# A change to a kernel

A Trainium2 kernel in Tile. Each change is traced through the code before it is run; then its result is given, and at the end why.

## The inputs

From the reference program:

~~~python
D_MODEL = 1024
BATCH = 1
SEQ = 512
DEPTH = 1
D_MIX = D_MODEL
HEAD_DIM = 64
ATTN_WIDTH = D_MIX // 2
CONV_WIDTH = D_MIX - ATTN_WIDTH
N_HEADS = ATTN_WIDTH // HEAD_DIM
N_KV_HEADS = 2
GQA_GROUP = N_HEADS // N_KV_HEADS
KV_WIDTH = N_KV_HEADS * HEAD_DIM
N_CONV_GROUPS = CONV_WIDTH // HEAD_DIM
WINDOW = 128
CONV_K = 3
IN_WIDTH = ATTN_WIDTH + 2 * KV_WIDTH + 3 * CONV_WIDTH
N_KEYS = 128
N_EXPERTS = N_KEYS * N_KEYS
PEER_HEADS = 8
PEER_TOPK = 16
D_KEY = 256
D_HALF = D_KEY // 2
PEER_CHUNK = 128
EPS = 1e-6
NEG = -1e30
DEPTH_2 = 2
N_MIXERS = 2
MLA_HEADS = 8
MLA_Q_LORA = 256
MLA_KV_LORA = 256
MLA_NOPE = 128
MLA_ROPE = 64
MLA_V = 128
ROPE_THETA = 10000.0
Q_BLOCK = 128
HGRN_HEADS = 8
HGRN_DK = D_MODEL // HGRN_HEADS
HGRN_DV = D_MODEL // HGRN_HEADS
HGRN_CHUNK = 64
D_FF = ((8 * D_MODEL // 3 + 255) // 256) * 256
D_PLE = 256
LN_EPS = 1e-5
RMS_EPS = 1e-6
DEEPNORM_ALPHA = (2 * DEPTH_2) ** 0.25
DEEPNORM_BETA = (8 * DEPTH_2) ** -0.25
_drawn_inputs = setup_inputs
def setup_inputs(seed=0):
    out = dict(first_inputs(seed))
    for name, value in second_inputs(seed + 1).items():
        if name != "x":
            out[name + "_2"] = value
    return out
def setup_inputs(seed=0):
    import zlib
    import numpy as np
    out = dict(_drawn_inputs(seed))
    spreads = {}
    factors = {'norm1_g': 3.454,
     'b_in': 3.007,
     'attn_sinks': 8.0,
     'attn_out_g': 5.021,
     'conv_out_g': 5.349,
     'b_out': 4.044,
     'norm2_g': 4.016,
     'final_g': 3.237,
     'mla_q_norm_2': 8.0,
     'mla_kv_norm_2': 8.0,
     'hgrn_lb_logits_2': 8.0,
     'hgrn_out_norm_2': 5.839}
    for name, (base, spread) in spreads.items():
        noise = np.random.default_rng([zlib.crc32(name.encode()), seed]).standard_normal(out[name].shape)
        drawn = base * np.exp(spread * noise) if base else spread * noise
        out[name] = __import__('jax').numpy.asarray(drawn.astype(out[name].dtype))
    for name, factor in factors.items():
        out[name] = (out[name] * factor).astype(out[name].dtype)
    return out
~~~

## The kernel

This version passes the check below. Parts that the changes do not touch are left out, as marked.

~~~python
import itertools
import numpy as np
import concourse.bass as bass
import concourse.tile as tile
from concourse import mybir
from concourse.masks import make_identity
F32 = mybir.dt.float32
F16 = mybir.dt.float16
F32R = mybir.dt.float32r
I32 = mybir.dt.int32
U32 = mybir.dt.uint32
AF = mybir.ActivationFunctionType
ALU = mybir.AluOpType
AX = mybir.AxisListType
PSUM = bass.MemoryType.PSUM
DRAM = bass.MemoryType.DRAM
def _kn(w, ncol):
    K, N = w.shape
    return np.ascontiguousarray(
        w.reshape(K // 128, 128, N // ncol, ncol).transpose(2, 1, 0, 3)
    ).reshape(N // ncol, 128, K // 128 * ncol)
def _kh(w, kk):
    K, N = w.shape
    return np.ascontiguousarray(
        w.reshape(K // 128 // kk, kk, 128, N // 512, 512).transpose(3, 0, 2, 1, 4)
    ).reshape(N // 512, K // 128 // kk, 128, kk * 512)
_COLS = [
# ... lines 28 to 33 left out
_ROWS = ["gate1", "gate2", "b_out", "final_g", "ln_mix_g0", "ln_mix_b0", "ln_ffn_g0", "ln_ffn_b0",
         "ln_mix_g1", "ln_mix_b1", "ln_ffn_g1", "ln_ffn_b1"]
_LEVELS = (64, 32, 16, 8, 4, 2, 1)
_ALPHA = float(np.float32(4.0 ** 0.25))
_COLAT = {}
# ... lines 39 to 42 left out
_NCOLS = _n
_WIN_PERM = np.concatenate(
# ... lines 45 to 50 left out
def _layout(i):
    f = np.float32
    L = {}
    b_ada = i["b_ada"].reshape(6, 1024)
    vec = {
# ... lines 56 to 63 left out
        "inv_freq": np.tile((10000.0 ** (-np.arange(0, 64, 2) / 64.0)).astype(f), 4),
# ... lines 65 to 123 left out
    sq, tq = q, np.arange(128)[None, :]
# ... lines 125 to 130 left out
class _Kernel:
    def __init__(self, tc, a, dbg=None):
        self.tc, self.nc, self.a, self.dbg = tc, tc.nc, a, dbg or (lambda *x: None)
    def col(self, name, j=0, n=1):
        o = _COLAT[name][0] + j
        return self.cols[:, o:o + n]
    def bcast_row(self, pool, src, n, name, tag=None, bufs=1):
        t = pool.tile([128, n], F32, tag=tag or name, name=name, bufs=bufs)
        self.nc.sync.dma_start(t, bass.AP(tensor=src.tensor, offset=src.offset, ap=[[0, 128], [1, n]]))
        return t
    def brow(self, pool, name, bufs=5):
        return self.bcast_row(pool, self.a["rows"][_ROWS.index(name)], 1024, "brow", "b4", bufs)
    def split(self, full, h, l, eng="act"):
        nc = self.nc
        if eng == "act":
            nc.scalar.activation(h, full, AF.Copy)
        else:
            nc.vector.tensor_copy(h, full)
        nc.vector.tensor_tensor(l, full, h.bitcast(F32), ALU.subtract)
    def wload(self, src):
        n = src.shape[-1]
        raw = self.wpool.tile([128, n], F32, tag="raw", name="raw", bufs=4)
        self.nc.sync.dma_start(raw, src)
        wh = self.wpool.tile([128, n], F32R, tag="wh", name="wh", bufs=5)
        wl = self.wpool.tile([128, n], F32R, tag="wl", name="wl", bufs=5)
        self.split(raw, wh, wl)
        return wh, wl
    def mm3(self, out, A, B, first, last):
        nc = self.nc
        nc.tensor.matmul(out, A[0], B[0], start=first, stop=False)
        nc.tensor.matmul(out, A[0], B[1], start=False, stop=False)
        nc.tensor.matmul(out, A[1], B[0], start=False, stop=last)
    def gemm_fm(self, xs, chunks, consume):
        K = len(xs)
        for c, src in enumerate(chunks):
            wh, wl = self.wload(src)
            wh = wh.rearrange("p (k n) -> p k n", k=K)
            wl = wl.rearrange("p (k n) -> p k n", k=K)
            for m in range(wh.shape[2] // 128):
                ps = self.psa.tile([128, 512], F32, tag="a", name="psa")
                s = slice(m * 128, m * 128 + 128)
                for k in range(K):
                    self.mm3(ps, (wh[:, k, s], wl[:, k, s]), xs[k], k == 0, k == K - 1)
                consume(c * (wh.shape[2] // 128) + m, ps)
    def gemm_tm(self, xs, halves, consume):
        K = len(xs)
        for n, chunks in enumerate(halves):
            ws = []
            for src in chunks:
                wh, wl = self.wload(src)
                wh = wh.rearrange("p (k n) -> p k n", n=512)
                wl = wl.rearrange("p (k n) -> p k n", n=512)
                ws += [(wh[:, k, :], wl[:, k, :]) for k in range(wh.shape[1])]
            for t in range(4):
                ps = self.psv.tile([128, 512], F32, tag="v", name="psv")
                s = slice(t * 128, t * 128 + 128)
                for k in range(K):
                    self.mm3(ps, (xs[k][0][:, s], xs[k][1][:, s]), ws[k], k == 0, k == K - 1)
                consume(n, t, ps)
    def rstd(self, out, ss, scale, eps_tile):
        self.nc.scalar.activation(out, ss, AF.Sqrt, bias=eps_tile, scale=scale)
        self.nc.vector.reciprocal(out, out)
    def to_fm(self, xn, A, B, n=8):
        nc = self.nc
        xs = []
        for k in range(n):
            pt = self.pst.tile([128, 512], F32, tag="t", name="pt")
            for t in range(4):
                nc.tensor.transpose(pt[:, t * 128:(t + 1) * 128], xn[t][:, k * 128:(k + 1) * 128],
                                    self.ident)
            full = self.work.tile([128, 512], F32, tag="full", name="full", bufs=2)
            h = self.xpool.tile([128, 512], F32R, tag="xh", name="xh", bufs=8)
            l = self.xpool.tile([128, 512], F32R, tag="xl", name="xl", bufs=8)
            if A is None:
                nc.vector.tensor_copy(full, pt)
                nc.scalar.activation(h, pt, AF.Copy)
            elif B is None:
                nc.vector.tensor_scalar(full, pt, A[:, k:k + 1], None, ALU.mult)
                nc.scalar.activation(h, pt, AF.Copy, scale=A[:, k:k + 1])
            else:
                nc.vector.tensor_scalar(full, pt, A[:, k:k + 1], B[:, k:k + 1], ALU.mult, ALU.add)
                nc.scalar.activation(h, pt, AF.Identity, bias=B[:, k:k + 1], scale=A[:, k:k + 1])
            nc.vector.tensor_tensor(l, full, h.bitcast(F32), ALU.subtract)
            xs.append((h, l))
        return xs
    def rms_tokens(self, x, pool, d=1024, eps=None):
        nc = self.nc
        xn = []
        for t in range(4):
            j = self.work.tile([128, d], F32, tag="sq", name="sq", bufs=1)
            ss = self.small.tile([128, 1], F32, tag="ss", name="ss", bufs=4)
            nc.scalar.activation(j, x[t], AF.Square, accum_out=ss)
            r = self.small.tile([128, 1], F32, tag="r", name="r", bufs=4)
            self.rstd(r, ss, 1.0 / d, self.eps6)
            o = pool.tile([128, d], F32, tag="b4", name="xn", bufs=5)
            nc.vector.tensor_scalar(o, x[t], r, None, ALU.mult)
            xn.append(o)
        return xn
    def ada_acc(self, s, pool, bufs=5):
        nc = self.nc
        acc = pool.tile([128, 1024], F32, tag="b4", name="acc", bufs=bufs)
        for k in range(8):
            w = self.wpool.tile([128, 1024], F32, tag="raw", name="rawa", bufs=4)
            nc.sync.dma_start(w, self.a["w_ada"][s, k])
            if k == 0:
                nc.vector.tensor_scalar(acc, w, self.sc[:, 0:1], None, ALU.mult)
            else:
                nc.vector.scalar_tensor_tensor(acc, w, self.sc[:, k:k + 1], acc, ALU.mult, ALU.add)
            if k < 7:
                yield
        self.acc = acc
    def ada_col(self, s, bias, out, pool, plus=0.0, bufs=5):
        nc = self.nc
        yield from self.ada_acc(s, pool, bufs)
        pt = self.pst.tile([128, 512], F32, tag="t", name="ptc")
        for j in range(8):
            nc.tensor.matmul(pt[:, j:j + 1], self.acc[:, j * 128:(j + 1) * 128], self.ones[:, 0:1])
        nc.vector.scalar_tensor_tensor(out, pt[:, 0:8], plus, self.col(bias, 0, 8), ALU.add, ALU.add)
        yield
    def ada_row(self, s, brow, out, pool, bufs=5):
        nc = self.nc
        yield from self.ada_acc(s, pool, bufs)
        nc.sync.dma_start(out, bass.AP(tensor=self.a["rows"].tensor,
                                       offset=self.a["rows"][_ROWS.index(brow)].offset,
                                       ap=[[0, 128], [1, 1024]]))
        for h in range(2):
            pt = self.pst.tile([128, 512], F32, tag="t", name="ptr")
            nc.tensor.matmul(pt, self.ones, self.acc[:, h * 512:(h + 1) * 512])
            c = slice(h * 512, h * 512 + 512)
            nc.vector.tensor_tensor(out[:, c], pt, out[:, c], ALU.add)
        yield
    def mixer0(self):
        tc, nc, a = self.tc, self.nc, self.a
        with tc.tile_pool(name="m0", bufs=1) as p:
            xt = []
            for t in range(4):
                x = self.res.tile([128, 1024], F32, tag="res", name="x", bufs=4)
                nc.sync.dma_start(x, a["x"][t * 128:(t + 1) * 128, :])
                xt.append(x)
            self.sc = self.const.tile([128, 8], F32, name="sc")
            nc.scalar.activation(self.sc, self.col("c", 0, 8), AF.Silu)
            swmask = p.tile([128, 256], F32, name="swmask")
            nc.sync.dma_start(swmask, a["k_swmask"])
            blk = p.tile([128, 128], F32, name="blk")
            nc.sync.dma_start(blk, a["k_blk64"])
            sinks = self.bcast_row(p, a["sinks"], 8, "sinks")
            ada = {n: p.tile([128, 8], F32, name=n) for n in ("s1p", "B1", "s2p", "B2")}
            ada["gate1"] = p.tile([128, 1024], F32, name="gate1")
            for _ in self.ada_col(1, "b_scale1", ada["s1p"], p, plus=1.0):
                pass
            A1 = self.const.tile([128, 8], F32, name="A1")
# ... lines 282 to 292 left out
            for j in range(4):
                mixh.append(p.tile([128, 512], F32R, name=f"mixh{j}"))
                mixl.append(p.tile([128, 512], F32R, name=f"mixl{j}"))
            vt = p.tile([128, 4, 128], F32, name="vt")
            def consume(n, ps):
                b = self.col("b_in", n)
                next(later, None)
                next(later, None)
                if n < 5:
                    o = p.tile([128, 512], F32, name=f"qk{n}")
                    nc.scalar.activation(o, ps, AF.Identity, bias=b)
                    qk[n] = o
                elif n == 5:
                    o = p.tile([128, 512], F32, tag="cv0", name="vfm", bufs=2)
                    nc.scalar.activation(o, ps, AF.Identity, bias=b)
                    pt = self.pst.tile([128, 512], F32, tag="t", name="ptv")
                    for t in range(4):
                        nc.tensor.transpose(pt[:, t * 128:(t + 1) * 128], o[:, t * 128:(t + 1) * 128],
                                            self.ident)
                    nc.vector.tensor_copy(vt.rearrange("p a b -> p (a b)"), pt)
                    for blkn in range(4):
                        self.sw_block(p, blkn, qk, vt, swmask, sinks, oall)
                else:
                    j, g = divmod(n - 6, 3)
                    if g < 2:
                        o = p.tile([128, 512], F32, tag=f"cv{g}", name=f"cv{g}", bufs=2)
                        nc.scalar.activation(o, ps, AF.Identity, bias=b)
                        conv_in[g] = o
                        return
                    z = p.tile([128, 514], F32, tag="z", name="z", bufs=2)
                    nc.vector.memset(z[:, 0:2], 0.0)
                    nc.vector.scalar_tensor_tensor(z[:, 2:514], ps, b, conv_in[1], ALU.add, ALU.mult)
                    cw = [self.col("conv_w", i * 4 + j) for i in range(3)]
                    o = p.tile([128, 512], F32, tag="cvo", name="cvo", bufs=2)
                    nc.vector.tensor_scalar(o, z[:, 0:512], cw[0], None, ALU.mult)
                    nc.vector.scalar_tensor_tensor(o, z[:, 1:513], cw[1], o, ALU.mult, ALU.add)
                    nc.vector.scalar_tensor_tensor(o, z[:, 2:514], cw[2], o, ALU.mult, ALU.add)
                    nc.vector.tensor_tensor(o, o, conv_in[0], ALU.mult)
                    sq = p.tile([128, 512], F32, tag="cvs", name="cvs", bufs=1)
                    nc.scalar.activation(sq, o, AF.Square)
                    pt = self.pst.tile([128, 512], F32, tag="t", name="ptms")
                    nc.tensor.matmul(pt, blk, sq)
                    r = p.tile([128, 512], F32, tag="cvr", name="cvr", bufs=2)
                    nc.scalar.activation(r, pt, AF.Sqrt, bias=self.eps6, scale=1.0 / 64)
                    nc.vector.reciprocal(r, r)
                    nc.vector.scalar_tensor_tensor(o, o, self.col("conv_out_g", j), r, ALU.mult, ALU.mult)
                    self.split(o, mixh[j], mixl[j])
            oall = p.tile([128, 4, 512], F32, name="oall")
# ... lines 341 to 343 left out
            bo = self.brow(p, "b_out")
            nc.vector.tensor_tensor(bo, bo, gate1, ALU.mult)
            for t in range(4):
                nc.gpsimd.tensor_tensor(xt[t], xt[t], bo, ALU.add)
            x1 = xt
            def consume2(n, t, ps):
                s = slice(n * 512, n * 512 + 512)
                tmp = self.work.tile([128, 512], F32, tag="full", name="wo", bufs=2)
                nc.vector.tensor_tensor(tmp, ps, gate1[:, s], ALU.mult)
                nc.vector.tensor_tensor(x1[t][:, s], x1[t][:, s], tmp, ALU.add)
            self.gemm_tm(mix,
                         [[a["w_out"][n, c] for c in range(4)] for n in range(2)], consume2)
            A2 = self.const.tile([128, 8], F32, name="A2")
# ... lines 357 to 361 left out
    def sw_block(self, p, n, qk, vt, swmask, sinks, oall):
        nc = self.nc
        W = 128 if n == 0 else 256
        lo = max(0, (n - 1) * 128)
        nb = W // 128
        po = self.psv.tile([128, 512], F32, tag="v", name="po")
        for g in range(2):
            b = g * 64
            sk = sinks[:, g * 4:g * 4 + 4]
            S = p.tile([128, 4, 256], F32, tag="b4", name="S", bufs=5)
            for h in range(4):
                pt = self.pst.tile([128, 512], F32, tag="t", name="pts")
# ... lines 374 to 376 left out
            m = self.small.tile([128, 4], F32, tag="m4", name="m4", bufs=2)
            nc.vector.tensor_reduce(m, S[:, :, :W], AX.X, ALU.max)
            nc.vector.tensor_tensor(m, m, sk, ALU.max)
            nm = self.small.tile([128, 4], F32, tag="nm4", name="nm4", bufs=2)
            nc.vector.tensor_scalar(nm, m, -1.0, None, ALU.mult)
            es = self.small.tile([128, 4], F32, tag="es4", name="es4", bufs=2)
            nc.vector.tensor_tensor(es, sk, m, ALU.subtract)
            nc.scalar.activation(es, es, AF.Exp)
            sm = self.small.tile([128, 4], F32, tag="sm4", name="sm4", bufs=2)
# ... lines 386 to 390 left out
            for h in range(4):
                pt = self.pst.tile([128, 512], F32, tag="t", name="ptt")
                for j in range(nb):
                    nc.tensor.transpose(pt[:, j * 128:(j + 1) * 128], S[:, h, j * 128:(j + 1) * 128], self.ident)
                et = p.tile([128, 256], F32, tag="et", name="et", bufs=3)
# ... lines 396 to 403 left out
    def sw_finish(self, p, oall):
        nc = self.nc
        out = []
        ss = self.small.tile([128, 32], F32, name="ss32")
        for n in range(4):
            sq = p.tile([128, 1024], F32, tag="b4", name="osq", bufs=5)
            nc.scalar.activation(sq[:, 0:512], oall[:, n, :], AF.Square)
            nc.vector.tensor_reduce(ss[:, n * 8:(n + 1) * 8], sq[:, 0:512].rearrange("p (h d) -> p h d", d=64), AX.X, ALU.add)
        self.rstd(ss, ss, 1.0 / 64, self.eps6)
        o3 = oall.rearrange("p n (h d) -> p (n h) d", d=64)
        nc.vector.tensor_tensor(o3, o3, ss[:, :, None].to_broadcast([128, 32, 64]), ALU.mult)
        for j in range(4):
            pt = self.pst.tile([128, 512], F32, tag="t", name="pto")
            for n in range(4):
                nc.tensor.transpose(pt[:, n * 128:(n + 1) * 128], oall[:, n, j * 128:(j + 1) * 128], self.ident)
            g = self.col("attn_out_g", j)
            full = self.work.tile([128, 512], F32, tag="full", name="fullo", bufs=2)
            nc.vector.tensor_scalar(full, pt, g, None, ALU.mult)
            h = self.xpool.tile([128, 512], F32R, tag="xh", name="xh", bufs=8)
            l = self.xpool.tile([128, 512], F32R, tag="xl", name="xl", bufs=8)
            self.split(full, h, l)
            out.append((h, l))
        return out
    def expert_in(self, e2):
        wh, wl = self.wload(self.a["peer_u"][e2])
        ps = self.psa.tile([128, 512], F32, tag="a", name="psu")
        for k in range(8):
            s = slice(k * 128, k * 128 + 128)
            self.mm3(ps, (wh[:, s], wl[:, s]), self.xs2[k], k == 0, k == 7)
        return ps
    def top16(self, v, i, s):
        nc = self.nc
        for r in range(2):
            e = slice(r * 8, r * 8 + 8)
            nc.vector.max(v[:, e], s)
            nc.vector.max_index(i[:, e], v[:, e], s)
            if r == 0:
                nc.vector.match_replace(s, v[:, e], s, -3.0e38)
    def peer_route(self, p, G, early):
        nc, a = self.nc, self.a
        iota = p.tile([128, 128], F32, name="iota")
        nc.gpsimd.iota(iota, pattern=[[1, 128]], base=0, channel_multiplier=0,
                       allow_small_or_imprecise_dtypes=True)
        iota16 = p.tile([128, 128], F16, name="iota16")
        nc.vector.tensor_copy(iota16, iota)
        I = [p.tile([128, 4, 8, 16], U32, name=f"i{h}") for h in range(2)]
        SC = p.tile([128, 4, 8, 16], F32, name="SC")
        CI = p.tile([128, 4, 8, 16], U32, name="CI")
        qT = {}
        def consume(n, ps):
            if n % 2 == 0:
                qT["k"] = p.tile([128, 2, 128], F32, tag="keys", name="keys", bufs=2)
                nc.sync.dma_start(qT["k"].rearrange("p a b -> p (a b)"), a["keys"][:, n * 128:(n + 2) * 128])
            o = p.tile([128, 512], F32, tag="qT", name="qT", bufs=2)
            nc.scalar.activation(o, ps, AF.Copy)
            pt = self.pst.tile([128, 512], F32, tag="t", name="ptsc")
            for t in range(4):
                nc.tensor.matmul(pt[:, t * 128:(t + 1) * 128], o[:, t * 128:(t + 1) * 128], qT["k"][:, n % 2, :])
            sc = p.tile([128, 4, 128], F32, tag="sc", name="sc", bufs=4)
            nc.scalar.activation(sc.rearrange("p a b -> p (a b)"), pt, AF.Copy)
            qT[n] = sc
            if n % 2 == 0:
                return
            h = n // 2
            for t in range(4):
                if t % 2 == 0:
                    early()
                V = [self.small.tile([128, 16], F32, tag=f"v{x}", name=f"v{x}", bufs=2) for x in range(2)]
                for x in range(2):
                    self.top16(V[x], I[x][:, t, h, :], qT[n - 1 + x][:, t, :])
                cand = p.tile([128, 16, 16], F32, tag="cand", name="cand", bufs=2)
                nc.vector.tensor_tensor(cand, V[0][:, :, None].to_broadcast([128, 16, 16]),
                                        V[1][:, None, :].to_broadcast([128, 16, 16]), ALU.add)
                self.top16(SC[:, t, h, :], CI[:, t, h, :], cand.rearrange("p a b -> p (a b)"))
        self.gemm_fm(self.xs2, [a["w_query"][c] for c in range(16)], consume)
        for t in range(4):
            sc = SC[:, t]
            g = p.tile([128, 8, 16], F32, tag="g", name="g", bufs=2)
            nc.vector.tensor_tensor(g, sc, sc[:, :, 0:1].to_broadcast([128, 8, 16]), ALU.subtract)
            nc.scalar.activation(g, g, AF.Exp)
            sm = self.small.tile([128, 8], F32, tag="gs", name="gs", bufs=2)
# ... lines 485 to 488 left out
            for x in range(2):
                ii = p.tile([128, 8, 16], F32, tag=f"if{x}", name=f"if{x}", bufs=1)
                nc.vector.tensor_copy(ii, I[x][:, t])
                ai = p.tile([128, 8, 16], U32, tag="ai", name="ai", bufs=2)
# ... lines 493 to 496 left out
                af = p.tile([128, 8, 16], F32, tag="af", name="af", bufs=2)
                nc.vector.tensor_copy(af, ai)
                e = p.tile([128, 8, 16], F32, tag=f"e{x}", name=f"e{x}", bufs=2)
                early()
                for hh in range(2):
                    hs = slice(hh * 4, hh * 4 + 4)
                    eq = p.tile([128, 64, 16], F32, tag="eq", name="eq", bufs=1)
# ... lines 504 to 512 left out
            pt = self.pst.tile([128, 512], F32, tag="t", name="ptr")
            for n, src in enumerate((es[0], es[1], g)):
                nc.tensor.transpose(pt[:, n * 128:(n + 1) * 128], src.rearrange("p h k -> p (h k)"), self.ident)
            eT = p.tile([128, 256], F32, tag="eT", name="eT", bufs=2)
            nc.vector.tensor_copy(eT, pt[:, 0:256])
            g14 = p.tile([128, 128], F32, tag="g14", name="g14", bufs=2)
            nc.vector.tensor_scalar(g14, pt[:, 256:384], 16384.0, None, ALU.mult)
            g16 = p.tile([128, 128], F16, tag="g16", name="g16", bufs=2)
            nc.vector.tensor_copy(g16, g14)
            gh = p.tile([128, 128], F32, tag="gh", name="gh", bufs=2)
            nc.vector.tensor_copy(gh, g16)
            nc.vector.tensor_tensor(g14, g14, gh, ALU.subtract)
            for c in range(4):
                gt = p.tile([128, 128, 32], F32, tag="gt", name="gt", bufs=2)
                for q in range(8):
                    if q % 2 == 0:
                        early()
                    pg = self.psv.tile([128, 4, 128], F32, tag="v", name="pg")
                    for r in range(4):
                        tk = c * 32 + q * 4 + r
                        o1 = p.tile([128, 128], F16, tag="o1", name="o1", bufs=8)
                        o2 = p.tile([128, 2, 128], F16, tag="o2", name="o2", bufs=8)
                        nc.vector.tensor_scalar(o1, iota16, eT[:, tk:tk + 1], None, ALU.is_equal)
                        e2 = eT[:, 128 + tk:129 + tk]
                        if tk % 2:
                            o3 = p.tile([128, 128], F16, tag="o3", name="o3", bufs=4)
# ... lines 539 to 549 left out
    def peer(self):
        tc, nc, a = self.tc, self.nc, self.a
        NE = 92
        with tc.tile_pool(name="peerd", bufs=1, space=DRAM) as pd:
            G = [pd.tile([128, 4096], F32, name=f"G{c}") for c in range(16)]
            AD = [pd.tile([128, 512], F32, name=f"AD{e}") for e in range(NE)]
            todo = list(range(NE))
            with tc.tile_pool(name="p1", bufs=1) as p:
                def early():
                    if not todo:
                        return
                    e2 = todo.pop(0)
                    ga = p.tile([128, 512], F32, tag="ga", name="ga", bufs=2)
                    nc.scalar.activation(ga, self.expert_in(e2), AF.Gelu)
                    nc.sync.dma_start(AD[e2], ga)
# ... lines 565 to 567 left out
            with tc.tile_pool(name="p2", bufs=1) as p:
                acc = [p.tile([128, 1024], F32, name=f"acc{t}") for t in range(4)]
                groups = list(range(NE, 128, 4)) + list(range(0, NE, 4))
                for gi, e0 in enumerate(groups):
                    g = p.tile([128, 16, 4, 32], F32, tag="g", name="g", bufs=2)
# ... lines 573 to 576 left out
                    for e in range(4):
                        e2 = e0 + e
                        ga = p.tile([128, 512], F32, tag="ga", name="ga", bufs=3)
                        if e2 < NE:
                            nc.sync.dma_start(ga, AD[e2])
                        else:
                            nc.scalar.activation(ga, self.expert_in(e2), AF.Gelu)
                        nc.vector.tensor_tensor(ga.rearrange("p (c t) -> p c t", t=32),
                                                ga.rearrange("p (c t) -> p c t", t=32), g[:, :, e, :], ALU.mult)
                        h = p.tile([128, 512], F32R, tag="wgh", name="wgh", bufs=8)
                        l = p.tile([128, 512], F32R, tag="wgl", name="wgl", bufs=8)
                        self.split(ga, h, l)
                        ws.append((h, l))
                    if gi == 2:
                        gate2 = p.tile([128, 1024], F32, name="gate2")
                        gsteps = self.ada_row(5, "gate2", gate2, p, 1)
                    if gi >= 2:
                        next(gsteps, None)
                    vs = [self.wload(a["peer_v"][e0 + e]) for e in range(4)]
                    for t in range(4):
                        s = slice(t * 128, t * 128 + 128)
                        for n in range(2):
                            c = slice(n * 512, n * 512 + 512)
                            ps = self.psv.tile([128, 512], F32, tag="v", name="psv")
# ... lines 601 to 612 left out
    def ln_tokens(self, z):
        nc = self.nc
        for t in range(4):
            st = self.small.tile([128, 2, 6], F32, tag="bn", name="bn", bufs=4)
            for h in range(2):
                nc.vector.bn_stats(st[:, h], z[t][:, h * 512:(h + 1) * 512])
            mv = self.small.tile([128, 2], F32, tag="mv", name="mv", bufs=4)
            nc.vector.bn_aggr(mv, st)
            r = self.small.tile([128, 1], F32, tag="r", name="r", bufs=4)
            self.rstd(r, mv[:, 1:2], 1.0, self.eps5)
            nc.vector.tensor_scalar(z[t], z[t], mv[:, 0:1], r, ALU.subtract, ALU.mult)
        return z
    def affine(self, p, zn, g, b, bufs=5):
        nc = self.nc
        gr = self.brow(p, g, bufs)
        br = self.brow(p, b, bufs) if b else None
        y = []
        for t in range(4):
            o = self.res.tile([128, 1024], F32, tag="res", name="y", bufs=4)
            nc.gpsimd.tensor_tensor(o, zn[t], gr, ALU.mult)
            if b:
                nc.gpsimd.tensor_tensor(o, o, br, ALU.add)
            y.append(o)
        return y
    def proj_ln(self, p, ks, w, y):
        nc = self.nc
        z = [p.tile([128, 1024], F32, tag="b4", name="z", bufs=5) for _ in range(4)]
        def consume(n, t, ps):
            s = slice(n * 512, n * 512 + 512)
            nc.vector.scalar_tensor_tensor(z[t][:, s], y[t][:, s], _ALPHA, ps, ALU.mult, ALU.add)
        self.gemm_tm(ks, [[self.a[w][n, c] for c in range(4)] for n in range(2)], consume)
        return self.ln_tokens(z)
    def mla(self):
        tc, nc, a = self.tc, self.nc, self.a
        with tc.tile_pool(name="mla", bufs=1) as p:
            xn = self.rms_tokens(self.x1, p)
            xs = self.to_fm(xn, self.col("final_g", 0, 8), None)
            y = self.affine(p, xn, "final_g", None)
            for t in range(4):
                self.dbg("xf", y[t], t)
            causal = p.tile([128, 128], F32, name="causal")
            nc.sync.dma_start(causal, a["k_causal"])
            cos, sin = self.rope_tables(p)
            cn = [p.tile([128, 512], F32, tag="cn", name="cn", bufs=4) for _ in range(4)]
            def cdown(n, t, ps):
                for x in range(2):
                    v = ps[:, x * 256:(x + 1) * 256]
                    j = self.work.tile([128, 1024], F32, tag="sq", name="sq", bufs=1)
                    ss = self.small.tile([128, 1], F32, tag="ss", name="ss", bufs=4)
                    nc.scalar.activation(j[:, :256], v, AF.Square, accum_out=ss)
                    r = self.small.tile([128, 1], F32, tag="r", name="r", bufs=4)
                    self.rstd(r, ss, 1.0 / 256, self.eps6)
                    nc.vector.tensor_scalar(cn[t][:, x * 256:(x + 1) * 256], v, r, None, ALU.mult)
            self.gemm_tm(xs, [[a["w_down"][0, c] for c in range(4)]], cdown)
            hold = {}
            def rope(out):
                def f(ps, part):
                    o = p.tile([128, 512], F32, tag=f"rp{part}", name="rp", bufs=2)
                    nc.vector.tensor_tensor(o, ps, cos if part == 0 else sin, ALU.mult)
                    hold[part] = o
                    if part:
                        nc.vector.tensor_tensor(out, hold[0], o, ALU.add)
                return f
            kr = p.tile([128, 512], F32, name="kr")
            self.gemm_fm(xs, [a["w_krope"][c] for c in range(2)], lambda n, ps: rope(kr)(ps, n))
            cs = self.to_fm(cn, self.col("qkv_norm", 0, 4), None, n=4)
            qn = [p.tile([128, 512], F32, name=f"qn{h}") for h in range(8)]
            kn = [p.tile([128, 512], F32, name=f"kn{h}") for h in range(8)]
            qr = [p.tile([128, 512], F32, name=f"qr{h}") for h in range(4)]
            v = [p.tile([128, 1024], F32, tag="b4", name="v", bufs=5) for t in range(4)]
            def cuv(n, t, ps):
                nc.scalar.activation(v[t][:, n * 512:(n + 1) * 512], ps, AF.Copy)
            self.gemm_tm(cs[2:], [[a["w_uv"][n, 0]] for n in range(2)], cuv)
            def cuk(n, ps):
                nc.scalar.activation(kn[n], ps, AF.Copy)
            self.gemm_fm(cs[2:], [a["w_uk"][c] for c in range(2)], cuk)
            def cuq(n, ps):
                if n < 8:
                    nc.scalar.activation(qn[n], ps, AF.Copy)
                else:
                    rope(qr[(n - 8) // 2])(ps, n % 2)
            self.gemm_fm(cs[:2], [a["w_uq"][c] for c in range(4)], cuq)
            os = []
            sc = float(np.float32(192.0 ** -0.5))
            for h in range(8):
                rb = (h % 2) * 64
                po = self.psv.tile([128, 512], F32, tag="v", name="po")
                for i in range(4):
                    W = (i + 1) * 128
                    q = slice(i * 128, W)
                    ps = self.psa.tile([128, 512], F32, tag="a", name="pss")
# ... lines 704 to 707 left out
                    m = self.small.tile([128, 1], F32, tag="mx", name="mx", bufs=4)
                    nc.vector.tensor_reduce(m, ps[:, :W], AX.X, ALU.max)
                    nc.vector.tensor_scalar(m, m, -sc, None, ALU.mult)
                    E = p.tile([128, 512], F32, tag="cn", name="E", bufs=4)
                    l = self.small.tile([128, 1], F32, tag="l", name="l", bufs=4)
# ... lines 713 to 715 left out
                    pt = self.pst.tile([128, 512], F32, tag="t", name="pte")
                    for j in range(i + 1):
                        nc.tensor.transpose(pt[:, j * 128:(j + 1) * 128], E[:, j * 128:(j + 1) * 128], self.ident)
                    et = p.tile([128, 512], F32, tag="rp0", name="et", bufs=2)
# ... lines 720 to 723 left out
                hh = self.xpool.tile([128, 512], F32R, tag="xh", name="xh", bufs=8)
                ll = self.xpool.tile([128, 512], F32R, tag="xl", name="xl", bufs=8)
# ... lines 726 to 732 left out
    def rope_tables(self, p):
        nc, a = self.nc, self.a
        pi_ = p.tile([128, 512], I32, tag="cn", name="posi", bufs=4)
        nc.sync.dma_start(pi_, bass.AP(tensor=a["pos"].tensor, offset=a["pos"].offset, ap=[[0, 128], [1, 512]]))
        sign = self.small.tile([128, 1], F32, name="sign", bufs=1)
        nc.sync.dma_start(sign, a["k_sign"])
        ang = p.tile([128, 512], F32, tag="cn", name="ang", bufs=4)
        nc.vector.tensor_copy(ang, pi_)
        nc.vector.tensor_scalar(ang, ang, self.col("inv_freq"), None, ALU.mult)
        k = p.tile([128, 512], F32, tag="cn", name="kk", bufs=4)
# ... lines 743 to 752 left out
        sin = p.tile([128, 512], F32, name="sin")
        nc.scalar.activation(sin, ang, AF.Sin)
        nc.vector.tensor_scalar(sin, sin, sign, None, ALU.mult)
        cos = p.tile([128, 512], F32, name="cos")
# ... lines 757 to 760 left out
    def ffn_ple(self, j, last):
        tc, nc, a = self.tc, self.nc, self.a
        with tc.tile_pool(name="ffn", bufs=1) as p:
            y, xs = self.y, self.xs
            z = [p.tile([128, 1024], F32, name=f"z{t}") for t in range(4)]
            for f0 in range(0, 22, 4):
# ... lines 767 to 769 left out
                def cgu(n, ps):
                    if n % 2 == 0:
                        hold["g"] = p.tile([128, 512], F32, tag="sg", name="sg", bufs=2)
                        nc.scalar.activation(hold["g"], ps, AF.Silu)
                        return
                    g = hold["g"]
                    nc.vector.tensor_tensor(g, g, ps, ALU.mult)
                    h = p.tile([128, 512], F32R, tag="ah", name="ah", bufs=8)
                    l = p.tile([128, 512], F32R, tag="al", name="al", bufs=8)
                    self.split(g, h, l)
                    act.append((h, l))
                self.gemm_fm(xs, [a[f"ffn_in{j}"][c] for f in fs for c in (2 * f, 2 * f + 1)], cgu)
                vs = [self.wload(a[f"ffn_dn{j}"][f]) for f in fs]
                for t in range(4):
                    s = slice(t * 128, t * 128 + 128)
                    for n in range(2):
                        c = slice(n * 512, n * 512 + 512)
                        ps = self.psv.tile([128, 512], F32, tag="v", name="psd")
# ... lines 788 to 795 left out
            for k in range(2):
                raw = p.tile([128, 512], F32, tag="sg", name="pT", bufs=2)
                nc.sync.dma_start(raw, a[f"pT{j}"][k])
                h = p.tile([128, 512], F32R, tag="ah", name="ph", bufs=8)
                l = p.tile([128, 512], F32R, tag="al", name="pl", bufs=8)
                self.split(raw, h, l)
                ps2.append((h, l))
            pp = [p.tile([128, 1024], F32, name=f"pp{t}") for t in range(4)]
            def cp(n, t, ps):
                nc.scalar.activation(pp[t][:, n * 512:(n + 1) * 512], ps, AF.Copy)
            self.gemm_tm(ps2, [[a[f"ple_p{j}"][n, 0]] for n in range(2)], cp)
            self.ln_tokens(z)
            gs = self.to_fm(z, self.col(f"ln_ffn_g{j}", 0, 8), self.col(f"ln_ffn_b{j}", 0, 8))
            y = self.affine(p, z, f"ln_ffn_g{j}", f"ln_ffn_b{j}", 2)
            for t in range(4):
                self.dbg(f"lnf{j}", y[t], t)
            def cg(n, t, ps):
                s = slice(n * 512, n * 512 + 512)
                g = p.tile([128, 512], F32, tag="sg", name="sgm", bufs=2)
                nc.scalar.activation(g, ps, AF.Sigmoid)
                nc.vector.tensor_tensor(g, g, pp[t][:, s], ALU.mult)
                nc.vector.tensor_tensor(y[t][:, s], y[t][:, s], g, ALU.add)
                if last:
                    nc.sync.dma_start(a["out"][t * 128:(t + 1) * 128, s], y[t][:, s])
# ... lines 820 to 823 left out
    def hgrn(self):
        tc, nc, a = self.tc, self.nc, self.a
        with tc.tile_pool(name="hg", bufs=1) as p:
            y = self.y
            lb = self.small.tile([128, 8], F32, name="lb", bufs=1)
            om = self.small.tile([128, 8], F32, name="om", bufs=1)
            t0 = self.small.tile([128, 8], F32, name="lt0", bufs=1)
            t1 = self.small.tile([128, 8], F32, name="lt1", bufs=1)
# ... lines 832 to 844 left out
            masks = p.tile([128, 8, 128], I32, name="masks")
            nc.sync.dma_start(masks.rearrange("p a b -> p (a b)"), a["k_levels"])
            xs = self.to_fm(y, None, None)
            v = [p.tile([128, 1024], F32, name=f"hv{t}") for t in range(4)]
            def cv(n, t, ps):
                nc.scalar.activation(v[t][:, n * 512:(n + 1) * 512], ps, AF.Copy)
            self.gemm_tm(xs, [[a["w_hv"][n, c] for c in range(4)] for n in range(2)], cv)
            o = [p.tile([128, 1024], F32, tag="b4", name="ho", bufs=5) for t in range(4)]
            ss = self.small.tile([128, 4, 8], F32, name="hss", bufs=1)
            T = lambda tag, n=2: p.tile([128, 512], F32, tag=tag, name=tag, bufs=n)
            hold = {}
            def cfq(n, ps):
                h = n // 2
                if n % 2 == 0:
# ... lines 859 to 866 left out
                    G = T("G")
# ... lines 868 to 877 left out
            sgate = [p.tile([128, 1024], F32, name=f"hgt{t}") for t in range(4)]
            def cgate(n, t, ps):
                nc.scalar.activation(sgate[t][:, n * 512:(n + 1) * 512], ps, AF.Silu)
# ... lines 881 to 892 left out
    def hgrn_head(self, p, T, h, q, k, G, v, o, ss, masks):
        nc = self.nc
        A = T("A")
# ... lines 896 to 898 left out
        for li, m in enumerate(_LEVELS):
            nb = 512 // (2 * m)
            D = T("D")
# ... lines 902 to 909 left out
            pt = self.pst.tile([128, 512], F32, tag="t", name="pl")
# ... lines 911 to 915 left out
        D = T("D")
        nc.vector.tensor_tensor(D, q, k, ALU.mult)
        pt = self.pst.tile([128, 512], F32, tag="t", name="pd")
# ... lines 919 to 921 left out
        D = T("D")
# ... lines 923 to 927 left out
        pt = self.pst.tile([128, 512], F32, tag="t", name="pk")
# ... lines 929 to 933 left out
        et = self.small.tile([128, 4], F32, tag="et4", name="et4", bufs=2)
# ... lines 935 to 937 left out
        po = self.psv.tile([128, 512], F32, tag="v", name="pho")
        S = None
        for c in range(4):
# ... lines 941 to 944 left out
            if c < 3:
                pn = self.pst.tile([128, 512], F32, tag="t", name="pS")
                nc.tensor.matmul(pn[:, :128], kT[:, s], v[c][:, hs])
                Sn = p.tile([128, 128], F32, tag="S", name="S", bufs=3)
# ... lines 949 to 952 left out
                S = Sn
        sq = T("D")
# ... lines 955 to 958 left out
    def run(self, stop=99):
        tc, nc, a = self.tc, self.nc, self.a
        from contextlib import ExitStack
        with ExitStack() as st:
            E = st.enter_context
            self.const = E(tc.tile_pool(name="const", bufs=1))
            self.small = E(tc.tile_pool(name="small", bufs=2))
            self.work = E(tc.tile_pool(name="work", bufs=2))
            self.wpool = E(tc.tile_pool(name="wring", bufs=3))
            self.xpool = E(tc.tile_pool(name="xs", bufs=8))
            self.res = E(tc.tile_pool(name="res", bufs=4))
            self.psa = E(tc.tile_pool(name="psa", bufs=3, space=PSUM))
            self.psv = E(tc.tile_pool(name="psv", bufs=3, space=PSUM))
            self.pst = E(tc.tile_pool(name="pst", bufs=2, space=PSUM))
            self.ident = self.const.tile([128, 128], F32, name="ident")
            make_identity(nc, self.ident)
            self.ones = self.const.tile([128, 128], F32, name="ones")
            nc.vector.memset(self.ones, 1.0)
            self.eps6 = self.const.tile([128, 1], F32, name="eps6")
            nc.vector.memset(self.eps6, 1e-6)
            self.eps5 = self.const.tile([128, 1], F32, name="eps5")
            nc.vector.memset(self.eps5, 1e-5)
            self.cols = self.const.tile([128, _NCOLS], F32, name="cols")
# ... lines 982 to 990 left out
_OUTS = [((1, 512, 1024), np.float32)]
def kernel(**inputs):
# ... lines 993 to 997 left out
    for name, v in arrays.items():
        a[name[3:]] = nc.dram_tensor(name, v.shape, mybir.dt.from_np(v.dtype), kind="ExternalInput").ap()
    a["out"] = nc.dram_tensor("out", (512, 1024), F32, kind="ExternalOutput").ap()
# ... lines 1001 to 1005 left out
~~~

## The check

Each version is built for the chip and then run in the instruction-level simulator with its race detector on. The run must end, and the outputs must be finite and agree with the reference within bounds. A version can fail by a data race, a semaphore race, a deadlock, NaN or inf, wrong values, a read of memory that it has not written, or a refusal by the build. The simulator fills memory that was never written with NaN and refuses most reads of bytes that still belong to an earlier tile. Tile gives a tile its slot at its first write; tiles of one tag take their slots in the order in which the code first writes them, while other ready work may be reordered; a deadlock over slots is found when the kernel is built. The race detector takes semaphore waits and drains, with what follows from them, as order. Queue order serves between TensorE's matmuls and transposes, except in the row-tile case below; on another engine it does not order a compute instruction's write after an earlier compute instruction's read, whatever the distance. It also counts as data races, when nothing orders them, two engines on one PSUM bank and 32-partition quadrant, reads included; two matmuls from different row tiles of one tiling mode into one bank and quadrant; and two Pool instructions in which different Q7 cores both read or both write the same 16 partitions, the cores being counted from each operand's start partition. A wait on an engine's compute instruction covers its earlier compute instructions. Most reads of SBUF or PSUM bytes last written under another tensor's name are refused, padding included.

## Change 1, to the kernel above

~~~diff
--- before.py
+++ after.py
@@ -138,7 +138,7 @@
         t = pool.tile([128, n], F32, tag=tag or name, name=name, bufs=bufs)
         self.nc.sync.dma_start(t, bass.AP(tensor=src.tensor, offset=src.offset, ap=[[0, 128], [1, n]]))
         return t
-    def brow(self, pool, name, bufs=5):
+    def brow(self, pool, name, bufs=4):
         return self.bcast_row(pool, self.a["rows"][_ROWS.index(name)], 1024, "brow", "b4", bufs)
     def split(self, full, h, l, eng="act"):
         nc = self.nc
@@ -222,15 +222,15 @@
             nc.scalar.activation(j, x[t], AF.Square, accum_out=ss)
             r = self.small.tile([128, 1], F32, tag="r", name="r", bufs=4)
             self.rstd(r, ss, 1.0 / d, self.eps6)
-            o = pool.tile([128, d], F32, tag="b4", name="xn", bufs=5)
+            o = pool.tile([128, d], F32, tag="b4", name="xn", bufs=4)
             nc.vector.tensor_scalar(o, x[t], r, None, ALU.mult)
             xn.append(o)
         return xn
-    def ada_acc(self, s, pool, bufs=5):
-        nc = self.nc
-        acc = pool.tile([128, 1024], F32, tag="b4", name="acc", bufs=bufs)
+    def ada_acc(self, s, pool):
+        nc = self.nc
+        acc = pool.tile([128, 1024], F32, tag="acc", name="acc", bufs=1)
         for k in range(8):
-            w = self.wpool.tile([128, 1024], F32, tag="raw", name="rawa", bufs=4)
+            w = pool.tile([128, 1024], F32, tag="rawa", name="rawa", bufs=2)
             nc.sync.dma_start(w, self.a["w_ada"][s, k])
             if k == 0:
                 nc.vector.tensor_scalar(acc, w, self.sc[:, 0:1], None, ALU.mult)
@@ -239,17 +239,17 @@
             if k < 7:
                 yield
         self.acc = acc
-    def ada_col(self, s, bias, out, pool, plus=0.0, bufs=5):
-        nc = self.nc
-        yield from self.ada_acc(s, pool, bufs)
+    def ada_col(self, s, bias, out, pool, plus=0.0):
+        nc = self.nc
+        yield from self.ada_acc(s, pool)
         pt = self.pst.tile([128, 512], F32, tag="t", name="ptc")
         for j in range(8):
             nc.tensor.matmul(pt[:, j:j + 1], self.acc[:, j * 128:(j + 1) * 128], self.ones[:, 0:1])
         nc.vector.scalar_tensor_tensor(out, pt[:, 0:8], plus, self.col(bias, 0, 8), ALU.add, ALU.add)
         yield
-    def ada_row(self, s, brow, out, pool, bufs=5):
-        nc = self.nc
-        yield from self.ada_acc(s, pool, bufs)
+    def ada_row(self, s, brow, out, pool):
+        nc = self.nc
+        yield from self.ada_acc(s, pool)
         nc.sync.dma_start(out, bass.AP(tensor=self.a["rows"].tensor,
                                        offset=self.a["rows"][_ROWS.index(brow)].offset,
                                        ap=[[0, 128], [1, 1024]]))
@@ -319,7 +319,7 @@
                         nc.scalar.activation(o, ps, AF.Identity, bias=b)
                         conv_in[g] = o
                         return
-                    z = p.tile([128, 514], F32, tag="z", name="z", bufs=2)
+                    z = p.tile([128, 514], F32, tag="z", name="z", bufs=1)
                     nc.vector.memset(z[:, 0:2], 0.0)
                     nc.vector.scalar_tensor_tensor(z[:, 2:514], ps, b, conv_in[1], ALU.add, ALU.mult)
                     cw = [self.col("conv_w", i * 4 + j) for i in range(3)]
@@ -332,7 +332,7 @@
                     nc.scalar.activation(sq, o, AF.Square)
                     pt = self.pst.tile([128, 512], F32, tag="t", name="ptms")
                     nc.tensor.matmul(pt, blk, sq)
-                    r = p.tile([128, 512], F32, tag="cvr", name="cvr", bufs=2)
+                    r = p.tile([128, 512], F32, tag="cvr", name="cvr", bufs=1)
                     nc.scalar.activation(r, pt, AF.Sqrt, bias=self.eps6, scale=1.0 / 64)
                     nc.vector.reciprocal(r, r)
                     nc.vector.scalar_tensor_tensor(o, o, self.col("conv_out_g", j), r, ALU.mult, ALU.mult)
@@ -341,7 +341,7 @@
             self.gemm_fm(xs, [a["w_in"][c] for c in range(18)], consume)
             mix = self.sw_finish(p, oall) + list(zip(mixh, mixl))
             gate1 = ada["gate1"]
-            bo = self.brow(p, "b_out")
+            bo = self.brow(p, "b_out", 4)
             nc.vector.tensor_tensor(bo, bo, gate1, ALU.mult)
             for t in range(4):
                 nc.gpsimd.tensor_tensor(xt[t], xt[t], bo, ALU.add)
@@ -368,7 +368,7 @@
         for g in range(2):
             b = g * 64
             sk = sinks[:, g * 4:g * 4 + 4]
-            S = p.tile([128, 4, 256], F32, tag="b4", name="S", bufs=5)
+            S = p.tile([128, 4, 256], F32, tag="b4", name="S", bufs=4)
             for h in range(4):
                 pt = self.pst.tile([128, 512], F32, tag="t", name="pts")
                 nc.tensor.matmul(pt[:, :W], qk[h][b:b + 64, n * 128:(n + 1) * 128], qk[4][b:b + 64, lo:lo + W])
@@ -406,7 +406,7 @@
         out = []
         ss = self.small.tile([128, 32], F32, name="ss32")
         for n in range(4):
-            sq = p.tile([128, 1024], F32, tag="b4", name="osq", bufs=5)
+            sq = p.tile([128, 1024], F32, tag="b4", name="osq", bufs=4)
             nc.scalar.activation(sq[:, 0:512], oall[:, n, :], AF.Square)
             nc.vector.tensor_reduce(ss[:, n * 8:(n + 1) * 8], sq[:, 0:512].rearrange("p (h d) -> p h d", d=64), AX.X, ALU.add)
         self.rstd(ss, ss, 1.0 / 64, self.eps6)
@@ -589,7 +589,7 @@
                         ws.append((h, l))
                     if gi == 2:
                         gate2 = p.tile([128, 1024], F32, name="gate2")
-                        gsteps = self.ada_row(5, "gate2", gate2, p, 1)
+                        gsteps = self.ada_row(5, "gate2", gate2, p)
                     if gi >= 2:
                         next(gsteps, None)
                     vs = [self.wload(a["peer_v"][e0 + e]) for e in range(4)]
@@ -622,7 +622,7 @@
             self.rstd(r, mv[:, 1:2], 1.0, self.eps5)
             nc.vector.tensor_scalar(z[t], z[t], mv[:, 0:1], r, ALU.subtract, ALU.mult)
         return z
-    def affine(self, p, zn, g, b, bufs=5):
+    def affine(self, p, zn, g, b, bufs=4):
         nc = self.nc
         gr = self.brow(p, g, bufs)
         br = self.brow(p, b, bufs) if b else None
@@ -636,7 +636,7 @@
         return y
     def proj_ln(self, p, ks, w, y):
         nc = self.nc
-        z = [p.tile([128, 1024], F32, tag="b4", name="z", bufs=5) for _ in range(4)]
+        z = [p.tile([128, 1024], F32, tag="b4", name="z", bufs=4) for _ in range(4)]
         def consume(n, t, ps):
             s = slice(n * 512, n * 512 + 512)
             nc.vector.scalar_tensor_tensor(z[t][:, s], y[t][:, s], _ALPHA, ps, ALU.mult, ALU.add)
@@ -679,7 +679,7 @@
             qn = [p.tile([128, 512], F32, name=f"qn{h}") for h in range(8)]
             kn = [p.tile([128, 512], F32, name=f"kn{h}") for h in range(8)]
             qr = [p.tile([128, 512], F32, name=f"qr{h}") for h in range(4)]
-            v = [p.tile([128, 1024], F32, tag="b4", name="v", bufs=5) for t in range(4)]
+            v = [p.tile([128, 1024], F32, tag="b4", name="v", bufs=4) for t in range(4)]
             def cuv(n, t, ps):
                 nc.scalar.activation(v[t][:, n * 512:(n + 1) * 512], ps, AF.Copy)
             self.gemm_tm(cs[2:], [[a["w_uv"][n, 0]] for n in range(2)], cuv)
@@ -849,7 +849,7 @@
             def cv(n, t, ps):
                 nc.scalar.activation(v[t][:, n * 512:(n + 1) * 512], ps, AF.Copy)
             self.gemm_tm(xs, [[a["w_hv"][n, c] for c in range(4)] for n in range(2)], cv)
-            o = [p.tile([128, 1024], F32, tag="b4", name="ho", bufs=5) for t in range(4)]
+            o = [p.tile([128, 1024], F32, tag="b4", name="ho", bufs=4) for t in range(4)]
             ss = self.small.tile([128, 4, 8], F32, name="hss", bufs=1)
             T = lambda tag, n=2: p.tile([128, 512], F32, tag=tag, name=tag, bufs=n)
             hold = {}
~~~

### Trace

1. The hunks in order.
- `brow` default `bufs` goes 5→4 on tag "b4".
- `rms_tokens`: `xn` on "b4" goes 5→4.
- `ada_acc`: `acc` leaves "b4" for its own tag "acc" (1 slot). The weight tile leaves the `wpool` tag "raw" for the pool's tag "rawa" (2 slots). The `bufs` argument goes.
- `ada_col` and `ada_row` lose `bufs`.
- `z` and `cvr` in the conv branch go 2→1.
- The `b_out` call passes 4. `S` and `osq` on "b4" go 5→4.
- The `peer` call of `ada_row` drops its last argument.
- `affine` default goes 5→4. In `proj_ln`, `mla` and `hgrn`, tiles `z`, `v` and `ho` on "b4" go 5→4.

2. Does the new signature still fit its callers? `self.ada_col(1, "b_scale1", ada["s1p"], p, plus=1.0)` fits, and so does `self.ada_row(5, "gate2", gate2, p)`. The remaining calls are in the omitted part of mixer0 and cannot be checked.

3. Is `acc` safe with one slot? The first write is at k=0, `nc.vector.tensor_scalar(acc, w, self.sc[:, 0:1], ...)`. Trips k=1..7 add into it. The tail of `ada_col` reads `self.acc` in eight matmuls, and `ada_row` reads it in two. A following generator's k=0 write takes the slot after those matmuls. The matmuls need `acc`, `ones` and a "t" bank, none of which waits on the next `acc`. In the printed calls, each generator is drained before another starts or is advanced singly, so `self.acc` is assigned and read in the same resumption: there is no yield between `self.acc = acc` and the reads. This is sound.

4. Does "rawa" with two slots cycle? Load k=0 takes slot 0, k=1 slot 1, and k=2 waits for the Vector read of k=0. That read needs only its DMA, `sc` and `acc`. At k=7 the same holds with k=5. No cycle arises. The bytes are written by `nc.sync.dma_start(w, ...)` before the read, and all operands are SBUF tiles on VectorE.

5. `z` with one slot: for j=0 the memset and `scalar_tensor_tensor` fill all 514 columns, and three taps read them. For j=1 the memset takes the slot after j=0's last tap, which depends on nothing from j=1. `cvr` is written by the Sqrt, inverted, and read once by the product with `conv_out_g`; the next Sqrt waits for that. j=3 ends likewise. Both close on the fact that the last reader precedes the next first write and needs nothing from it.

6. mixer0 on "b4" with four slots: the four `xn` are consumed by an omitted part. `S` tiles come one per g: eight in all, each read by the transposes of its own block, so they rotate. `osq` is read by `tensor_reduce` at once. `bo` is a single tile, read by four Pool adds. No printed line holds four of these while asking for a fifth.

7. Space: in mixer0, "b4" gives back 4 KiB, `z` and `cvr` about 4 KiB, while "acc" adds 4 and "rawa" 8, so growth is about 4 KiB. In the `p2` pool the old one-slot "b4" goes, "acc" and "rawa" come, so growth is 8 KiB. Tags in omitted lines prevent a total for either, so nothing is decided here.

8. mla on "b4". Which tiles are live together? The lines are:
`xn = self.rms_tokens(self.x1, p)`
`xs = self.to_fm(xn, self.col("final_g", 0, 8), None)`
`y = self.affine(p, xn, "final_g", None)`.
Trips t=0..3 of `rms_tokens` first write `xn[0]`..`xn[3]` by `nc.vector.tensor_scalar(o, x[t], r, None, ALU.mult)`. With `bufs=4` these occupy slots 0, 1, 2 and 3 of tag "b4" in pool `p`.
`to_fm` reads each `xn[t]` in transposes, k=0..7, but it is not the last reader.

9. Inside `affine`, with `bufs=4` and `b=None`: `gr = self.brow(p, g, bufs)` goes through `bcast_row(pool, ..., 1024, "brow", "b4", bufs)`. Its tag is `tag or name` = "b4", in the same pool, so it is the fifth tile of that tag. Its first write is `self.nc.sync.dma_start(t, ...)`, which needs a slot. `br` is None and asks for nothing.

10. Can any of slots 0..3 be free at that DMA? A tile is released when all its accessors are done. The last accessor of `xn[t]` is `nc.gpsimd.tensor_tensor(o, zn[t], gr, ALU.mult)` for t=0, 1, 2 and 3. Each of these four reads `gr`. So:
- the DMA into `gr` waits for the release of `xn[0]` (or any other `xn`);
- that release waits for the Pool multiply on it;
- that multiply waits for the DMA into `gr`.

Every one of the four slots has the same dependence, so no order of ready work helps. Before the change the fifth slot held `gr` and the ring was open.

11. Could something else free a slot? Is `xn` copied first, or is the multiply in place on another tile? `o` comes from `self.res` tag "res", and its source is `zn[t]`, the tile itself. `bufs` is the default, since the call passes none. Every printed "b4" request in this pool now says 4 (`xn`, `brow`, `z`, `v`). Omitted mla lines come after these calls and cannot precede the first use.

12. Other places, briefly. `proj_ln` fills four `z` tiles; if an omitted line passes them to `affine` with the default, the same cycle arises, but that call is not printed. The `hgrn` `ho` tiles are in the same position. In ffn_ple, `affine(p, z, ..., 2)` has `z` under own names `z{t}`, so "b4" holds only the two rows, which closes it.

13. Weighing: steps 2 to 6 give no printed fault, and step 7 leaves space undecided. Steps 8 to 10 give a cycle that is certain on every schedule: four live `xn` hold all four "b4" slots while `gr`, needed to release any of them, asks for a fifth. The build should find this slot deadlock before anything is simulated. The forecast is a deadlock found at build time.

Verdict before the run: it deadlocks (chance of passing: 3 in 100).

### Result

The version deadlocked.

~~~text
DeadlockException: Deadlock detected!
Tile brow_18172 (needed by I-18173, InstDMACopy from kernel.py::139) is waiting for a slot of tag 'b4' of pool 'mla' (bufs=4); all of that tag's slots are held by xn_18058, xn_18066, xn_18074, xn_18082.
Tile psv_18560 (needed by I-18561, InstMatmult from kernel.py::160) is waiting for a slot of tag 'v' of pool 'psv' (bufs=3); all of that tag's slots are held by psv_18536, psv_18544, psv_18552.
Tile wh_19550 (needed by I-19552, InstActivation from kernel.py::146) is waiting for a slot of tag 'wh' (without tag= or offset=, a tile's tag is its name) of pool 'wring' (bufs=5); all of that tag's slots are held by wh_18532, wh_18570, wh_19532, wh_19538, wh_19544.
Tile raw_19676 (needed by I-19677, InstDMACopy from kernel.py::153) is waiting for a slot of tag 'raw' (without tag= or offset=, a tile's tag is its name) of pool 'wring' (bufs=4); all of that tag's slots are held by raw_19548, raw_19658, raw_19664, raw_19670.
Tile et_18899 (needed by I-18900, InstTensorCopy from kernel.py::720) is waiting for a slot of tag 'rp0' of pool 'mla' (bufs=2); all of that tag's slots are held by et_18861, et_18879.
Tile pte_18944 (needed by I-18945, InstMatmult from kernel.py::718) is waiting for a slot of tag 't' of pool 'pst' (bufs=2); all of that tag's slots are held by pte_18895, pte_18916.
Tile E_19024 (needed by I-19026, InstActivation from kernel.py::713) is waiting for a slot of tag 'cn' of pool 'mla' (bufs=4); all of that tag's slots are held by E_18939, E_18956, E_18975, E_18996.
Tile pss_19074 (needed by I-19075, InstMatmult from kernel.py::704) is waiting for a slot of tag 'a' of pool 'psa' (bufs=3); all of that tag's slots are held by pss_19017, pss_19034, pss_19053.
If the tiles on a line above must be live at the same time, raise bufs= for their tag or give some of them another tag.
  line 1001, in kernel: with tile.TileContext(nc) as tc:
~~~

## Trying a fix

Steps 8 to 10 found it: the message's brow_18172 is `gr`, asking by the DMA at line 139 for a fifth slot of "b4" (bufs=4), held by xn_18058, xn_18066, xn_18074 and xn_18082. The later seven waits follow. `proj_ln` tiles likely meet the same request.

~~~diff
--- before.py
+++ after.py
@@ -139,6 +139,6 @@
         self.nc.sync.dma_start(t, bass.AP(tensor=src.tensor, offset=src.offset, ap=[[0, 128], [1, n]]))
         return t
-    def brow(self, pool, name, bufs=4):
-        return self.bcast_row(pool, self.a["rows"][_ROWS.index(name)], 1024, "brow", "b4", bufs)
+    def brow(self, pool, name, bufs=4, tag="b4"):
+        return self.bcast_row(pool, self.a["rows"][_ROWS.index(name)], 1024, "brow", tag, bufs)
     def split(self, full, h, l, eng="act"):
         nc = self.nc
@@ -625,5 +625,5 @@
     def affine(self, p, zn, g, b, bufs=4):
         nc = self.nc
-        gr = self.brow(p, g, bufs)
+        gr = self.brow(p, g, 1, "rowg")
         br = self.brow(p, b, bufs) if b else None
         y = []
@@ -807,5 +807,5 @@
             self.ln_tokens(z)
             gs = self.to_fm(z, self.col(f"ln_ffn_g{j}", 0, 8), self.col(f"ln_ffn_b{j}", 0, 8))
-            y = self.affine(p, z, f"ln_ffn_g{j}", f"ln_ffn_b{j}", 2)
+            y = self.affine(p, z, f"ln_ffn_g{j}", f"ln_ffn_b{j}", 1)
             for t in range(4):
                 self.dbg(f"lnf{j}", y[t], t)
~~~

With `gr` in its own slot, the first Pool multiply can run and release a "b4" tile, whose slot `br` can take. Four slots of "b4" plus one "rowg" equal the old five; ffn keeps two rows in all by passing 1. A second `gr` waits only for finished multiplies. The main risk is the space growth of step 7, about 4 KiB in mixer0 and 8 KiB in `p2`; left-out "b4" users are a smaller one. Chance of passing: 77 in 100.

The patched version passed the check.

The run confirms that the slot cycle is gone and that the space feared in the forecast was enough; the patched version was not run on a chip. The patch cures the fault and keeps the smaller "b4" ring and the new `acc` and "rawa" tiles. In mla the one-slot "rowg" takes back the 4 KiB that the smaller ring saved, so nothing is saved there; in mixer0 the printed `b_out` call still uses "b4" with four slots. The word on `proj_ln` guesses at left-out calls. The ffn hunk was not tested alone.

## Why change 1 failed

The deciding rule is in the printed check: a tile takes its slot at its first write, and slot deadlocks are found at build. Before the change, `bufs=5` left one slot for the row beside the four `xn` tiles, so the first multiply could run and release its tile.

On a chip. The build stops while the instructions are being ordered, so no program exists and nothing reaches a chip.

The trace in hindsight. The forecast was right, and steps 8 to 10 decided it. The sums in step 7 recount correctly: in mixer0, 12 KiB added against about 8 returned; in `p2`, 12 added against 4 returned.

The patched version keeps the new `acc` and "rawa" tiles, so its pass settles their fit. Steps 2, 6 and 7 rested partly on left-out lines. The doubt in step 12 about `z` and `ho` was conditional on unprinted calls; in the patched version `affine` draws its gain row from "rowg", and only the bias row still asks "b4" for a slot, which the first released tile can supply.

To carry over. When a change lowers `bufs` on a shared tag, count the tiles live at each later request, and check whether the release of every holder depends, directly or through other instructions, on the tile still waiting for a slot.
